# A change to a kernel

A Trainium2 kernel in Tile. Each change is traced through the code before it is run; then its result is given, and at the end why.

## The inputs

From the reference program:

~~~python
D_MODEL = 1024
BATCH = 1
SEQ = 512
DEPTH = 2
ATT_HEADS = 8
ATT_KV_GROUPS = 2
ATT_HPG = ATT_HEADS // ATT_KV_GROUPS
HEAD_DIM = 64
D_ATT = ATT_HEADS * HEAD_DIM
D_KV = ATT_KV_GROUPS * HEAD_DIM
N_BRANCH = 3
CMP_LEN = 32
CMP_STRIDE = 16
CMP_HIDDEN = 256
SLC_BLOCK = 64
SLC_TOPN = 16
WINDOW = 512
Q_BLOCK = 128
SEL_FORCE = 1.0e4
REL_BUCKETS = 32
REL_MAX_DIST = 128
GMLP_GROUPS = 4
GMLP_GROUP_DIM = 64
D_GMLP = GMLP_GROUPS * GMLP_GROUP_DIM
GMLP_CHUNK = 128
SSM_HEADS = 4
SSM_HEAD_DIM = 64
D_SSM = SSM_HEADS * SSM_HEAD_DIM
SSM_GROUPS = 2
SSM_STATE = 128
SSM_CONV = 4
SSM_CHUNK = 256
D_XBC = D_SSM + 2 * SSM_GROUPS * SSM_STATE
D_MIX = D_ATT + D_GMLP + D_SSM
D_ATT_IN = D_ATT + 6 * D_KV + ATT_HEADS * N_BRANCH
D_GMLP_IN = 2 * D_GMLP
D_SSM_IN = D_SSM + D_XBC + SSM_HEADS
D_IN = D_ATT_IN + D_GMLP_IN + D_SSM_IN
D_FF = 2816
N_SUB = 3
ALPHA = (2 * DEPTH) ** 0.25
BETA = (8 * DEPTH) ** -0.25
LN_EPS = 1e-5
kernel_name = "hybrid_nsa_gmlp_ssd_macaron_deepnorm"
~~~

The reference program's inputs, by name, type and shape:

~~~text
x: float32 [1, 512, 1024]
c: float32 [1, 1024]
rel_bias: float32 [32, 8]
ada_w: float32 [2, 1024, 9216]
ada_b: float32 [2, 9216]
ln_g: float32 [2, 3, 1024]
ln_b: float32 [2, 3, 1024]
ffn_w1: float32 [2, 2, 1024, 2816]
ffn_w3: float32 [2, 2, 1024, 2816]
ffn_w2: float32 [2, 2, 2816, 1024]
w_in: float32 [2, 1024, 2844]
w_out: float32 [2, 1024, 1024]
cmp_pe: float32 [2, 2, 32, 64]
cmp_w1: float32 [2, 2, 2048, 256]
cmp_b1: float32 [2, 2, 256]
cmp_w2: float32 [2, 2, 256, 64]
gmlp_ln_g: float32 [2, 256]
gmlp_ln_b: float32 [2, 256]
gmlp_ws: float32 [2, 4, 128, 128]
gmlp_bs: float32 [2, 4, 128]
ssm_conv_w: float32 [2, 4, 768]
ssm_conv_b: float32 [2, 768]
ssm_dt_bias: float32 [2, 4]
ssm_a_log: float32 [2, 4]
ssm_d: float32 [2, 4]
ssm_norm_g: float32 [2, 256]
~~~

## The kernel

This version passes the check below. Parts that the changes do not touch are left out, as marked.

~~~python
import math
from contextlib import ExitStack
import numpy as np
import concourse.bass as bass
import concourse.tile as tile
from concourse import mybir
from concourse._compat import with_exitstack
F32 = mybir.dt.float32
F32R = mybir.dt.float32r
AF = mybir.ActivationFunctionType
ALU = mybir.AluOpType
PSUM = bass.MemoryType.PSUM
DRAM = bass.MemoryType.DRAM
D = 1024
T = 512
DEPTH = 2
NF = 22
HF = 11
ALPHA = (2 * DEPTH) ** 0.25
EPS = 1e-5
NEG = -1.0e30
GC = 0.044715
GS = math.sqrt(2.0 / math.pi)
NTILE = 18
CA = 284
RES = 4
BLANE = 640
QORDER = (3, 2, 1, 0)
@with_exitstack
def kernel_body(ctx: ExitStack, tc: tile.TileContext, a: dict, out: bass.AP,
                             subs=((0, 0), (0, 1), (0, 2), (1, 0), (1, 1), (1, 2))):
    nc = tc.nc
    V, S, G, PE = nc.vector, nc.scalar, nc.gpsimd, nc.tensor
    const = ctx.enter_context(tc.tile_pool(name="const", bufs=1))
    wp = ctx.enter_context(tc.tile_pool(name="wp", bufs=5))
    bp = ctx.enter_context(tc.tile_pool(name="bp", bufs=8))
    sp = {k: ctx.enter_context(tc.tile_pool(name=f"sp_{k}", bufs=n))
          for k, n in (("s", 16), ("T", 5), ("P", 8), ("q", 3))}
    t4 = ctx.enter_context(tc.tile_pool(name="t4", bufs=4))
    t1 = ctx.enter_context(tc.tile_pool(name="t1", bufs=1))
    psp = {k: ctx.enter_context(tc.tile_pool(name=f"ps_{k}", bufs=n, space=PSUM))
           for k, n in (("A", 4), ("H", 2), ("O", 2))}
    dram = ctx.enter_context(tc.tile_pool(name="dram", bufs=1, space=DRAM))
    count = [0]
    def nm(s):
        count[0] += 1
        return f"{s}_{count[0]}"
    def slab(s, pool="s", dt=F32):
        return sp[pool].tile([128, 512], dt, tag=pool, name=nm(s))
    def big(s):
        return bp.tile([128, 1024], F32, tag="b", name=nm(s))
    def tiny(s, n, dt=F32):
        rot = s in ("mx", "sm", "fc", "st", "mv", "rs", "nr", "gst", "ss")
        return (t4 if rot else t1).tile([128, n], dt, tag=f"t_{s}", name=nm(s))
    def bank(k, s):
        return psp[k].tile([128, 512], F32, tag=k, name=nm(s))
    def load(dst, src):
        nc.sync.dma_start(dst, src)
    def bcast_row(src, n):
        return bass.AP(tensor=src.tensor, offset=src.offset, ap=[[0, 128], [1, n]])
    def raw_t(src, n=1024):
        raw = wp.tile([128, 1024], F32, tag="raw", name=nm("raw"), bufs=4)
        load(raw[:, :n], src)
        return raw
    def wsplit(src, n=1024, gain=None):
        raw = raw_t(src, n)
        if gain is not None:
            V.tensor_mul(raw, raw, gain)
        hi = wp.tile([128, 1024], F32R, tag="hi", name=nm("whi"))
        S.copy(hi[:, :n], raw[:, :n])
        lo = wp.tile([128, 1024], F32R, tag="lo", name=nm("wlo"))
        V.tensor_sub(lo[:, :n], raw[:, :n], hi[:, :n].bitcast(F32))
        return hi, lo
    def mm3(o, lh, ll, rh, rl, first, last):
        PE.matmul(o, lh, rh, start=first, stop=False)
        PE.matmul(o, lh, rl, start=False, stop=False)
        PE.matmul(o, ll, rh, start=False, stop=last)
    cst = const.tile([128, 512], F32, name="cst")
    load(cst, a["cst"])
    ident = cst[:, 0:128]
    tri = cst[:, 128:256]
    trio = cst[:, 128:512]
    ones = const.tile([128, 128], F32, name="ones")
    V.memset(ones, 1.0)
    ones_r = const.tile([128, 128], F32R, name="ones_r")
    V.tensor_copy(ones_r, ones)
    mhalf = const.tile([128, 8], F32, name="mhalf")
    V.memset(mhalf, -0.5)
    mrec = const.tile([128, 1], F32, name="mrec")
    V.memset(mrec, -1.0 / D)
    csil = const.tile([128, 8], F32, name="csil")
    x_sb = const.tile([128, 4, 1024], F32, name="x_sb")
    hT_hi = const.tile([128, 4, 8, 128], F32R, name="hT_hi")
    hT_lo = const.tile([128, 4, 8, 128], F32R, name="hT_lo")
# ... lines 95 to 97 left out
    S.activation(c_th, c_in, AF.Tanh, scale=0.5)
    V.scalar_tensor_tensor(c_th, c_th, 1.0, c_in, op0=ALU.add, op1=ALU.mult)
    V.tensor_scalar(csil, c_th, 0.5, None, op0=ALU.mult)
    def ada_acc(l, s, j):
        acc = big("acc")
        G.memset(acc, 0.0)
        col = (s * 3 + j) * D
        load(acc[0:1, :], a["ada_b"][l:l + 1, col:col + D])
        for k in range(8):
            raw = raw_t(a["ada_w"][l, k * 128:(k + 1) * 128, col:col + D])
            V.scalar_tensor_tensor(acc, raw, csil[:, k:k + 1], acc, op0=ALU.mult, op1=ALU.add)
            yield acc
    def ada_sum(acc, finish):
        hi = wp.tile([128, 1024], F32R, tag="hi", name=nm("ahi"))
        S.copy(hi, acc)
        lo = wp.tile([128, 1024], F32R, tag="lo", name=nm("alo"))
        V.tensor_sub(lo, acc, hi.bitcast(F32))
        for q in range(2):
            ps = bank("O", "adaps")
            sl = slice(q * 512, (q + 1) * 512)
            PE.matmul(ps, ones_r, hi[:, sl], start=True, stop=False)
            PE.matmul(ps, ones_r, lo[:, sl], start=False, stop=True)
            finish(sl, ps)
    mods = {}
    def ada_row(l, s, j):
        d = dram.tile([1, 1024], F32, tag=nm("mod"), name=nm("mod"))
        for acc in ada_acc(l, s, j):
            yield
        def keep(sl, ps):
            S.copy(acc[0:1, sl], ps[0:1, :])
        ada_sum(acc, keep)
        load(d, acc[0:1, :])
        mods[l, s, j] = d
    def mod_bcast(dst, key):
        load(dst, bcast_row(mods[key][0], 1024))
    def mod_cols(dst, key):
        src = mods[key]
        load(dst, bass.AP(tensor=src.tensor, offset=src.offset, ap=[[1, 128], [128, 8]]))
    def gate_par(l, s, P):
        g = P["G"] = big("G")
        mod_bcast(g, (l, s, 2))
        w = 1.0 if s == 1 else 0.25
        V.tensor_scalar(g, g, 1.0, w, op0=ALU.add, op1=ALU.mult)
    def norm_par(l, s, P):
        P["lg"], P["lb"] = big("lg"), big("lb")
        load(P["lg"], bcast_row(a["ln_g"][l, s], 1024))
        load(P["lb"], bcast_row(a["ln_b"][l, s], 1024))
    def next_par(l, s, nl, ns, P):
        GA = P["GA"] = big("GA")
        mod_bcast(GA, (nl, ns, 1))
        V.scalar_tensor_tensor(GA, GA, 1.0, P["lg"], op0=ALU.add, op1=ALU.mult)
        BB = P["BB"] = tiny("BB", 8)
        sc, sh = tiny("scc", 8), tiny("shc", 8)
        load(BB, a["lnb_c"][l, s])
        mod_cols(sc, (nl, ns, 1))
        mod_cols(sh, (nl, ns, 0))
        V.scalar_tensor_tensor(BB, sc, 1.0, BB, op0=ALU.add, op1=ALU.mult)
        V.tensor_add(BB, BB, sh)
    def turn(b, v, banks):
        tiles = []
        for q in range(2):
            ps = bank(banks[q], "hps")
            for i in range(4):
                k = 4 * q + i
                PE.transpose(ps[:, i * 128:(i + 1) * 128], v[:, k * 128:(k + 1) * 128], ident)
            tiles.append(ps)
        return tiles
    def spread(b, tiles, BB):
        for q in range(2):
            t = slab("hsum", "q")
            t3 = t.rearrange("p (k t) -> p k t", k=4)
            V.tensor_tensor(t3, tiles[q].rearrange("p (k t) -> p k t", k=4),
                            BB[:, 4 * q:4 * q + 4].unsqueeze(2).to_broadcast([128, 4, 128]), op=ALU.add)
            hh = hT_hi[:, b, 4 * q:4 * q + 4, :]
            S.copy(hh, t3)
            V.tensor_sub(hT_lo[:, b, 4 * q:4 * q + 4, :], t3, hh.bitcast(F32))
    def rsqrt(dst, src, scale, eps, n):
        V.tensor_scalar(dst, src, scale, eps, op0=ALU.mult, op1=ALU.add)
        G.tensor_tensor(dst, dst, mhalf[:, :n], op=ALU.pow)
    def residual(b, y, first, sums=None):
        for q in range(2):
            x = x_sb[:, b, q * 512:(q + 1) * 512]
            if first:
                V.scalar_tensor_tensor(x, x, ALPHA, y[q], op0=ALU.mult, op1=ALU.add)
            else:
                V.tensor_tensor_reduce(out=x, in0=y[q], in1=x, scale=1.0, scalar=0.0, op0=ALU.add, op1=ALU.add,
                                       accum_out=sums[:, q:q + 1])
    def post_norm(b, y, P, last, banks):
        x = x_sb[:, b, :]
        st = tiny("st", 4)
        residual(b, y, False, st)
        mv = tiny("mv", 4)
        V.scalar_tensor_tensor(mv[:, 0:1], st[:, 0:1], st[:, 1:2], mrec, op0=ALU.add, op1=ALU.mult)
        z = big("z")
        S.activation(z, x, AF.Square, bias=mv[:, 0:1], accum_out=mv[:, 1:2])
        rsqrt(mv[:, 2:3], mv[:, 1:2], 1.0 / D, EPS, 1)
        G.tensor_mul(mv[:, 3:4], mv[:, 0:1], mv[:, 2:3])
        S.activation(z, x, AF.Identity, bias=mv[:, 3:4], scale=mv[:, 2:3])
        if last:
            for q in range(2):
                sl = slice(q * 512, (q + 1) * 512)
                V.tensor_mul(x[:, sl], z[:, sl], P["lg"][:, sl])
                V.tensor_add(x[:, sl], x[:, sl], P["lb"][:, sl])
                load(out[b * 128:(b + 1) * 128, sl], x[:, sl])
            return
        v = big("v")
        V.tensor_mul(v, z, P["GA"])
        spread(b, turn(b, v, banks), P["BB"])
        V.tensor_mul(x, z, P["lg"])
        V.tensor_add(x, x, P["lb"])
    def hT(t, b0, b1, k):
        return t[:, b0:b1, k, :]
    def tok(ps, b0, b1):
        return ps.rearrange("p (b t) -> p b t", b=4)[:, b0:b1, :]
    def project(ps, w, b0=0, b1=4):
        hi, lo = w
        o = tok(ps, b0, b1)
        for k in range(8):
            sl = slice(k * 128, (k + 1) * 128)
            mm3(o, hi[:, sl], lo[:, sl], hT(hT_hi, b0, b1, k), hT(hT_lo, b0, b1, k), k == 0, k == 7)
    def ffn(l, s, P, last, bg, lead_order):
        e = s // 2
        homes = ["s"] * 16 + ["T"] * 5 + ["P"]
        def swiglu(f, h1, h3):
            th = slab("th", "q")
            S.activation(th, h1, AF.Tanh, scale=0.5)
            V.scalar_tensor_tensor(th, th, 1.0, h1, op0=ALU.add, op1=ALU.mult)
            V.tensor_mul(th, th, h3)
            i = 2 * (f % HF)
            hi, lo = slab("ghi", homes[i], F32R), slab("glo", homes[i + 1], F32R)
            S.copy(hi, th)
            V.tensor_sub(lo, th, hi.bitcast(F32))
            return hi, lo
        for half in range(2):
            fs = list(range(half * HF, (half + 1) * HF))
            g = {}
            todo = list(fs)
            if half == 0:
                lead = [todo.pop(0), todo.pop(0)]
                w = {f: (wsplit(a["w1"][l, e, f]), wsplit(a["w3"][l, e, f])) for f in lead}
                ps = {f: (bank("A", "h1"), bank("A", "h3")) for f in lead}
                for b0 in lead_order:
                    for f in lead:
                        for j in range(2):
                            project(ps[f][j], w[f][j], b0, b0 + 2)
                for f in lead:
                    g[f] = swiglu(f, *ps[f])
                    bg()
            for f in todo:
                w1, w3 = wsplit(a["w1"][l, e, f]), wsplit(a["w3"][l, e, f])
                h1, h3 = bank("A", "h1"), bank("A", "h3")
                project(h1, w1)
                project(h3, w3)
                g[f] = swiglu(f, h1, h3)
                bg()
            while "G" not in P:
                bg(True)
            homes_y = ["H", "A", "A", "O"]
            y = [[bank(homes_y[b], "y") for _ in range(2)] for b in range(4)]
            def down(f, w, b):
                ts = slice(b * 128, (b + 1) * 128)
                for q in range(2):
                    sl = slice(q * 512, (q + 1) * 512)
                    mm3(y[b][q], g[f][0][:, ts], g[f][1][:, ts], w[0][:, sl], w[1][:, sl],
                        f == fs[0], f == fs[-1])
            for f in fs[:-RES]:
                w = wsplit(a["w2"][l, e, f], gain=P["G"])
                for b in range(4):
                    down(f, w, b)
            ws = [wsplit(a["w2"][l, e, f], gain=P["G"]) for f in fs[-RES:]]
            for b in range(4):
                for f, w in zip(fs[-RES:], ws):
                    down(f, w, b)
                if half == 0:
                    residual(b, y[b], True)
                else:
                    post_norm(b, y[b], P, last, "HH")
    def make_bias():
        rb = tiny("rb", 8)
        load(rb[0:32, :], a["rel_bias"])
        V.memset(rb[32:33, :], NEG)
        oh = big("oh")
        load(oh[0:33, 0:BLANE], a["onehot"])
        row = big("row")
        for q, n in ((0, 512), (1, 128)):
            ps = bank("O", "rowps")
            PE.matmul(ps[0:8, :n], rb[0:33, :], oh[0:33, q * 512:q * 512 + n], start=True, stop=True)
            V.tensor_copy(row[0:8, q * 512:q * 512 + n], ps[0:8, :n])
        d = dram.tile([8, 128, BLANE], F32, name="lane")
        for h in range(8):
            yield
            load(d[h], row[h:h + 1, 0:BLANE].unsqueeze(1).to_broadcast([1, 128, BLANE]))
        lane.append(d)
    def gelu2(dst, src, n):
        t = slab("gl", "q")
        S.activation(t[:, :n], src, AF.Square)
        V.tensor_mul(t[:, :n], t[:, :n], src)
        V.scalar_tensor_tensor(t[:, :n], t[:, :n], GC, src, op0=ALU.mult, op1=ALU.add)
        S.activation(t[:, :n], t[:, :n], AF.Tanh, scale=GS)
        V.scalar_tensor_tensor(dst, t[:, :n], 1.0, src, op0=ALU.add, op1=ALU.mult)
    def mixer(l, P, last, lane, params):
# ... lines 299 to 313 left out
        G.affine_select(w3v, w3v, pattern=[[0, 4], [1, 128]], compare_op=ALU.is_ge, fill=0.0, base=0,
                        channel_multiplier=-1)
        wa = [wsplit(a["wA"][l, :, c * 852:c * 852 + n], n) for c, n in ((0, 852), (1, 852), (2, 568))]
        wb = [wsplit(a["wB"][l, :, c * 1024:(c + 1) * 1024]) for c in range(2)]
        dtx, gts = tiny("dtx", 16), tiny("gts", 96)
        vS, vW = slab("vS"), slab("vW")
        gv = [slab("gv"), slab("gv")]
        gmv = tiny("gmv", 8)
        for b in range(4):
            ta, tb = bank("A", "tA"), bank("A", "tB")
            for k in range(8):
                i, o = divmod(k, 3)
                sl = slice(o * CA, (o + 1) * CA)
                mm3(ta[:, :CA], hT_hi[:, b, k, :], hT_lo[:, b, k, :], wa[i][0][:, sl], wa[i][1][:, sl], k == 0, k == 7)
            for k in range(8):
                i, o = divmod(k, 4)
                sl = slice(o * 256, (o + 1) * 256)
                mm3(tb[:, :256], hT_hi[:, b, k, :], hT_lo[:, b, k, :], wb[i][0][:, sl], wb[i][1][:, sl], k == 0, k == 7)
            V.tensor_add(dtx[:, b * 4:b * 4 + 4], ta[:, 0:4], dtb)
            S.activation(gts[:, b * 24:(b + 1) * 24], ta[:, 4:28], AF.Tanh, scale=0.5)
# ... lines 334 to 340 left out
        V.tensor_scalar(gts, gts, 0.5, 0.5, op0=ALU.mult, op1=ALU.add)
        grs = tiny("grs", 4)
        rsqrt(grs, gmv.rearrange("p (b t) -> p t b", t=2)[:, 1, :], 1.0, 4 * EPS, 4)
        for b in range(4):
            dst = gv[b // 2][:, (b % 2) * 256:(b % 2 + 1) * 256]
            V.tensor_scalar(dst, dst, gmv[:, 2 * b:2 * b + 1], grs[:, b:b + 1], op0=ALU.subtract, op1=ALU.mult)
            V.tensor_mul(dst, dst, gln_g)
            V.tensor_add(dst, dst, gln_b)
        cw = tiny("cw", 30)
        V.tensor_scalar(cw, p2[:, 416:446], 0.5, None, op0=ALU.mult)
        def proj(i):
            w = wsplit(a["wS"][l, i])
            ps = bank("A", "pj")
            project(ps, w)
            return ps
        def conv(i, y):
            ps = proj(i)
            V.tensor_scalar(y, ps, cw[:, i * 4 + 3:i * 4 + 4], cw[:, 24 + i:25 + i], op0=ALU.mult, op1=ALU.add)
            for j in range(1, 4):
                V.scalar_tensor_tensor(y[:, j:], ps[:, :T - j], cw[:, i * 4 + 3 - j:i * 4 + 4 - j], y[:, j:],
                                       op0=ALU.mult, op1=ALU.add)
            th = slab("cth", "q")
            S.activation(th, y, AF.Tanh)
            V.scalar_tensor_tensor(y, th, 1.0, y, op0=ALU.add, op1=ALU.mult)
        blocks = []
        def compress_in(j):
            ps = proj(10 + j).rearrange("p (t e) -> p e t", e=2)
            Y = slab("Y", "P")
# ... lines 369 to 382 left out
        def pair(t):
            return [t[:, 0:512], t[:, 512:1024]]
# ... lines 385 to 418 left out
        S.activation(u, u, AF.Exp, scale=-1.0)
        V.tensor_scalar(r, u, 2.0, None, op0=ALU.add)
# ... lines 421 to 426 left out
        V.scalar_tensor_tensor(pl, pl, 1.0, u, op0=ALU.add, op1=ALU.mult)
        V.tensor_scalar(r, dtx, 0.0, None, op0=ALU.max)
        V.scalar_tensor_tensor(dt, pl, 2.0, r, op0=ALU.mult, op1=ALU.add)
# ... lines 430 to 441 left out
        for i in range(2):
            ps = bank("H", "xtp")
            for b in range(4):
                PE.transpose(ps[:, b * 128:(b + 1) * 128], xs[i][:, b * 128:(b + 1) * 128], ident)
            S.copy(Xt[i], ps)
        ps = bank("H", "btp")
        for g in range(2):
            for b in range(2):
                PE.transpose(ps[:, (2 * g + b) * 128:(2 * g + b + 1) * 128], Bm[g][:, b * 128:(b + 1) * 128], ident)
        Bt, St = pair(big("BtSt"))
        S.copy(Bt, ps)
        yp = [bank("O", "yp"), bank("O", "yp")]
        csL, wd = tiny("csL", 4), tiny("wd", 8)
        for c in range(2):
            for g in range(2):
                cb = bank("H", "cb")
                for j in range(2):
                    h = 2 * g + j
# ... lines 460 to 478 left out
                for j in range(2):
                    h = 2 * g + j
                    k0 = 2 * c * 4 + h
                    L = slab("L", "P")
# ... lines 483 to 538 left out
        Q = {}
        lo_half, hi_half = slice(0, 64), slice(64, 128)
        hid = None
        for i in range(4):
            ps = proj(12 + i)
            qa, qb_ = slab("qa", dt=F32R), slab("qb", dt=F32R)
            for t, r, o in ((qa, lo_half, hi_half), (qb_, hi_half, lo_half)):
                S.activation(t[r, :], ps[r, :], AF.Copy, scale=0.125)
                V.scalar_tensor_tensor(t[o, :], ps[r, :], 0.125, t[r, :].bitcast(F32),
                                       op0=ALU.mult, op1=ALU.subtract)
            Q[0, i], Q[1, i] = qa, qb_
            if hid is None:
                hid = bank("A", "hid")
            w = [raw_t(a["cw1"][l, j, :, i * 1024:(i + 1) * 1024]) for j in range(2)]
            for c in range(4):
                k = i * 4 + c
                for j in range(2):
                    PE.matmul(hid[j * 64:(j + 1) * 64, 0:256], blocks[j][:, k * 64:(k + 1) * 64],
                              w[j][:, c * 256:(c + 1) * 256], start=(k == 0), stop=(k == 15))
        K = {}
        for br in (1, 2):
            ps = proj(15 + br)
            kh = [slab("kh", dt=F32R), slab("kh", dt=F32R)]
            kl = slab("kl", dt=F32R)
            for g, r, o in ((0, lo_half, hi_half), (1, hi_half, lo_half)):
                S.copy(kh[g][r, :], ps[r, :])
                V.tensor_sub(kl[r, :], ps[r, :], kh[g][r, :].bitcast(F32))
                S.copy(kh[g][o, :], ps[r, :])
            K[br] = (kh, kl)
        hb, gl = slab("hb", "q"), slab("hg", "q")
        V.tensor_add(hb[:, 0:256], hid[:, 0:256], b1)
        gelu2(gl[:, 0:256], hb[:, 0:256], 256)
        ps = bank("A", "gtp")
        for q in range(2):
            PE.transpose(ps[:, q * 128:(q + 1) * 128], gl[:, q * 128:(q + 1) * 128], ident)
        gT = slab("gT", "q")
        S.activation(gT[:, 0:256], ps[:, 0:256], AF.Copy, scale=0.5)
        ps = bank("A", "kvc")
        for q in range(2):
            PE.matmul(ps[:, 0:64], w2k[:, q * 128:(q + 1) * 128], gT[:, q * 128:q * 128 + 64],
                      start=(q == 0), stop=(q == 1))
        for g in range(2):
            for q in range(2):
                PE.matmul(ps[0:31, 64 + g * 64:128 + g * 64], gT[:, q * 128 + 64 + g * 32:q * 128 + 95 + g * 32],
                          w2v[:, q * 64:(q + 1) * 64], start=(q == 0), stop=(q == 1))
        kch, kcl, vcm = tiny("kch", 64, F32R), tiny("kcl", 64, F32R), tiny("vcm", 128)
        S.copy(kch, ps[:, 0:64])
        V.tensor_sub(kcl, ps[:, 0:64], kch.bitcast(F32))
        S.copy(vcm[0:31, :], ps[0:31, 64:192])
        params()
        for k, o in zip((4, 5, 6, 7), og + g2):
            o3 = tok(o, 0, 4)
            hh = hT_hi[:, :, k, :]
            S.copy(hh, o3)
            V.tensor_sub(hT_lo[:, :, k, :], o3, hh.bitcast(F32))
        wo = {}
        def wout(tiles, b):
            y = []
            for q in range(2):
                y.append(bank("O", "y"))
                sl = slice(q * 512, (q + 1) * 512)
                for k in tiles:
                    w = wo[k]
                    mm3(y[q], hT_hi[:, b, k, :], hT_lo[:, b, k, :], w[0][:, sl], w[1][:, sl],
                        k == tiles[0], k == tiles[-1])
            return y
        lanes = {}
        def score(p, qb, br):
            nk = (qb + 1) * 128
            nv = 8 * qb + 7
            nn = nv if br == 0 else nk
            if p not in lanes:
                lanes[p] = []
                for g, i in heads(p):
                    t = slab("T", "T")
                    src = lane[0][g * 4 + i]
                    load(t, bass.AP(tensor=src.tensor, offset=src.offset + 127, ap=[[BLANE - 1, 128], [1, 512]]))
                    lanes[p].append(t)
            qs = slice(qb * 128, (qb + 1) * 128)
            mx, sm = tiny("mx", 4), tiny("sm", 4)
            pr = []
            for e, (g, i) in enumerate(heads(p)):
                r = (lo_half, hi_half)[g]
                if br == 0:
                    kh, kl = kch[:, g * 32:g * 32 + nv + 1], kcl[r, g * 32:g * 32 + nv + 1]
                else:
                    kh, kl = K[br][0][g][:, :nk], K[br][1][r, :nk]
                ps = bank("A", "S")
                o = ps[:, :nn + nn % 2]
                PE.matmul(o, Q[g, i][:, qs], kh, start=True, stop=False)
                PE.matmul(o, Q[g, i][r, qs], kl, start=False, stop=True)
                pt = slab("P", "P")
                c0 = 128 * (3 - qb)
                bias = lanes[p][e]
                bias = bias[:, c0 + 31:c0 + 31 + 16 * (nv - 1) + 1:16] if br == 0 else bias[:, c0:]
                m = mx[:, e:e + 1]
                V.tensor_tensor_reduce(out=pt[:, :nn], in0=ps[:, :nn], in1=bias, scale=-1.0, scalar=3.0e38,
                                       op0=ALU.add, op1=ALU.min, accum_out=m)
                if br == 0 and qb == 0:
                    V.scalar_tensor_tensor(m, m, 1.0e29, m, op0=ALU.is_lt, op1=ALU.mult)
                S.activation(pt[:, :nn], pt[:, :nn], AF.Exp, bias=m, scale=-1.0, accum_out=sm[:, e:e + 1])
                pr.append(pt)
            fc = tiny("fc", 4)
            V.tensor_scalar(fc, sm, 1e-30, None, op0=ALU.max)
            V.reciprocal(fc, fc)
            gv4 = gts[:, qb * 24:(qb + 1) * 24].rearrange("p (g i r) -> p r g i", g=2, i=4)[:, br, :, 2 * p:2 * p + 2]
            f4 = fc.rearrange("p (g i) -> p g i", g=2)
            V.tensor_tensor(f4, f4, gv4, op=ALU.mult)
            for e in range(4):
                if br == 2:
                    S.activation(pr[e][:, :nn], pr[e][:, :nn], AF.Copy, scale=fc[:, e:e + 1])
                else:
                    V.tensor_scalar(pr[e][:, :nn], pr[e][:, :nn], fc[:, e:e + 1], None, op0=ALU.mult)
            return pr
        def heads(p):
            return [(0, 2 * p), (0, 2 * p + 1), (1, 2 * p), (1, 2 * p + 1)]
        def gather(p, qb, br, pr, op):
            nv = 8 * qb + 7
            for kb in range(1 if br == 0 else qb + 1):
                n = nv if br == 0 else 128
                tp = bank("H", "tp")
                for e in range(4):
                    PE.transpose(tp[0:n, e * 128:(e + 1) * 128], pr[e][:, kb * 128:kb * 128 + n], ident)
                pt = slab("pt", "q")
                S.copy(pt[0:n, :], tp[0:n, :])
                for g, r in ((0, lo_half), (1, hi_half)):
                    if br == 0:
                        v = vcm[0:n, g * 64:(g + 1) * 64]
                    else:
                        v = (vS, vW)[br - 1][:, kb * 128 + g * 64:kb * 128 + (g + 1) * 64]
                    PE.matmul(op[r, 0:256], v, pt[0:n, g * 256:(g + 1) * 256], start=(br == 0),
                              stop=(br == 2 and kb == qb))
            if br == 2:
                o3 = op[:, 0:256].rearrange("p (i t) -> p i t", i=2)
                hh = hT_hi[:, qb, 2 * p:2 * p + 2, :]
                S.copy(hh, o3)
                V.tensor_sub(hT_lo[:, qb, 2 * p:2 * p + 2, :], o3, hh.bitcast(F32))
        units = [(p, qb, br) for p in range(2) for qb in QORDER for br in range(3)]
        later = {}
        for n, (p, qb, br) in enumerate(units):
            if br == 2:
                later.setdefault(n + 1, []).append((p, qb))
        cur = score(*units[0])
        op = None
        for n, (p, qb, br) in enumerate(units + [(2, 0, 0), (2, 0, 0)]):
            nxt = score(*units[n + 1]) if n + 1 < len(units) else None
            if n < len(units):
                if br == 0:
                    op = bank("O", "op")
                gather(p, qb, br, cur, op)
            cur = nxt
            for (pp, b) in later.get(n, []):
                if pp == 0:
                    if not wo:
                        for k in (4, 5, 6, 7):
                            wo[k] = wsplit(a["wo"][l, k], gain=P["G"])
                    residual(b, wout((4, 5, 6, 7), b), True)
                else:
                    if 0 not in wo:
                        for k in (0, 1, 2, 3):
                            wo[k] = wsplit(a["wo"][l, k], gain=P["G"])
                    post_norm(b, wout((0, 1, 2, 3), b), P, last, "OO")
    BB0 = tiny("BB", 8)
    GA0 = big("GA")
    def scale0(sl, ps):
        V.tensor_scalar(GA0[:, sl], ps, 1.0, None, op0=ALU.add)
    for acc in ada_acc(*subs[0], 1):
        pass
    ada_sum(acc, scale0)
    for b in range(4):
        load(x_sb[:, b, :], a["x"][b * 128:(b + 1) * 128, :])
    turned = []
    for b, banks in enumerate(("HH", "AA", "AA")):
        v = big("v")
        V.tensor_mul(v, x_sb[:, b, :], GA0)
        turned.append(turn(b, v, banks))
    for acc in ada_acc(*subs[0], 0):
        pass
    ps = bank("O", "shps")
    for k in range(8):
        PE.matmul(ps[:, k:k + 1], acc[:, k * 128:(k + 1) * 128], ones[:, 0:1], start=True, stop=True)
    V.tensor_copy(BB0, ps[:, 0:8])
    for b in range(3):
        spread(b, turned[b], BB0)
    v = big("v")
    V.tensor_mul(v, x_sb[:, 3, :], GA0)
    spread(3, turn(3, v, "HH"), BB0)
    lane = []
    order = []
    for n, (l, s) in enumerate(subs):
        order.append((l, s, 2))
        if n + 1 < len(subs):
            order += [(*subs[n + 1], 1), (*subs[n + 1], 0)]
    share = {0: 7, 2: 4, 3: 5}
    def need(*key):
        if key not in mods:
            for _ in ada_row(*key):
                pass
    def make_bg(n, P):
        l, s = subs[n]
        items = [k for k in order if k not in mods][:share.get(n, 0)]
        total = 9 * len(items) + (8 if n == 0 else 0)
        done = [0, 0]
        def parts():
            for key in items:
                yield from ada_row(*key)
                if key == (l, s, 2):
                    gate_par(l, s, P)
                if n + 1 < len(subs) and key == (*subs[n + 1], 0):
                    next_par(l, s, *subs[n + 1], P)
                yield
                if n == 0 and key == items[-3]:
                    yield from make_bias()
        gen = parts()
        def bg(more=False):
            done[0] += 0 if more else 1
            want = done[1] + 1 if more else min(total, done[0] * total // 20)
            while done[1] < want:
                done[1] += 1
                next(gen, None)
        return bg
    for n, (l, s) in enumerate(subs):
        last = n == len(subs) - 1
        P = {}
        def params():
            norm_par(l, s, P)
            if (l, s, 2) in mods:
                gate_par(l, s, P)
            if not last and (*subs[n + 1], 0) in mods:
                next_par(l, s, *subs[n + 1], P)
        if s == 1:
# ... lines 770 to 772 left out
            need(l, s, 2)
            if not last:
                need(*subs[n + 1], 1)
                need(*subs[n + 1], 0)
            mixer(l, P, last, lane, params)
        else:
            params()
            after_mixer = n > 0 and subs[n - 1][1] == 1
            ffn(l, s, P, last, make_bg(n, P), (2, 0) if after_mixer and QORDER[0] == 3 else (0, 2))
def _constants():
    ident = np.eye(128, dtype=np.float32)
    tri = np.triu(np.ones((128, 128), np.float32))
    cst = np.concatenate([ident, tri, np.ones((128, 128), np.float32), tri], axis=1)
    dist = 511 - np.arange(BLANE)
    n = np.maximum(dist, 0)
    large = 16 + np.floor(np.log(np.maximum(n, 1) / 16) / math.log(8) * 16 + 1e-9).astype(np.int64)
    bucket = np.where(n < 16, n, np.minimum(large, 31))
    bucket = np.where(dist < 0, 32, bucket)
    onehot = (np.arange(33)[:, None] == bucket[None, :]).astype(np.float32)
    return cst, onehot
def layout(i):
    L = DEPTH
    A = {}
# ... lines 796 to 802 left out
        A[k] = f[k]
# ... lines 804 to 808 left out
    q0, kc, vc, ks, vs, kw, vw, gt = 0, 512, 640, 768, 896, 1024, 1152, 1280
# ... lines 810 to 812 left out
    tiles = [sx + ar(t * 128, (t + 1) * 128) for t in range(6)]
# ... lines 814 to 819 left out
    ws = w[:, :, np.concatenate(tiles)].reshape(L, 8, 128, NTILE, 128)
# ... lines 821 to 827 left out
    def rep(v, n=128):
        return np.repeat(v[:, None], n, axis=1)
# ... lines 830 to 833 left out
    w2 = f["cmp_w2"].reshape(L, 2, 2, 128, 64)
    w2k = np.tile(w2[:, 0], (1, 1, 1, 2)).transpose(0, 2, 1, 3).reshape(L, 128, 256)
# ... lines 836 to 844 left out
def kernel(**inputs):
# ... lines 846 to 850 left out
    aps = {k[3:-5]: nc.dram_tensor(k, v.shape, mybir.dt.from_np(v.dtype), kind="ExternalInput").ap()
           for k, v in arrays.items()}
    out = nc.dram_tensor("out_0_dram", (T, D), F32, kind="ExternalOutput").ap()
# ... lines 854 to 858 left out
~~~

## The check

Each version is built for the chip and then run in the instruction-level simulator with its race detector on. The run must end, and the outputs must be finite and agree with the reference within bounds. A version can fail by a data race, a semaphore race, a deadlock, NaN or inf, wrong values, a read of memory that it has not written, or a refusal by the build. The simulator fills memory that was never written with NaN and refuses most reads of bytes that still belong to an earlier tile. Tile gives a tile its slot at its first write; tiles of one tag take their slots in the order in which the code first writes them, while other ready work may be reordered; a deadlock over slots is found when the kernel is built.

## Change 1, to the kernel above

~~~diff
--- before.py
+++ after.py
@@ -26,6 +26,9 @@
 RES = 4
 BLANE = 640
 QORDER = (3, 2, 1, 0)
+ACT_SCALE = ()
+AX = mybir.AxisListType
+LOOK = 1
 @with_exitstack
 def kernel_body(ctx: ExitStack, tc: tile.TileContext, a: dict, out: bass.AP,
                              subs=((0, 0), (0, 1), (0, 2), (1, 0), (1, 1), (1, 2))):
@@ -39,7 +42,7 @@
     t4 = ctx.enter_context(tc.tile_pool(name="t4", bufs=4))
     t1 = ctx.enter_context(tc.tile_pool(name="t1", bufs=1))
     psp = {k: ctx.enter_context(tc.tile_pool(name=f"ps_{k}", bufs=n, space=PSUM))
-           for k, n in (("A", 4), ("H", 2), ("O", 2))}
+           for k, n in (("S", 3), ("H", 2), ("P", 1), ("Y", 2))}
     dram = ctx.enter_context(tc.tile_pool(name="dram", bufs=1, space=DRAM))
     count = [0]
     def nm(s):
@@ -71,6 +74,16 @@
         lo = wp.tile([128, 1024], F32R, tag="lo", name=nm("wlo"))
         V.tensor_sub(lo[:, :n], raw[:, :n], hi[:, :n].bitcast(F32))
         return hi, lo
+    def wsplit_s(src, gain):
+        raw = raw_t(src)
+        V.tensor_mul(raw, raw, gain)
+        hi = [slab("wsh", dt=F32R) for _ in range(2)]
+        lo = [slab("wsl", dt=F32R) for _ in range(2)]
+        for q in range(2):
+            r = raw[:, q * 512:(q + 1) * 512]
+            S.copy(hi[q], r)
+            V.tensor_sub(lo[q], r, hi[q].bitcast(F32))
+        return hi + lo
     def mm3(o, lh, ll, rh, rl, first, last):
         PE.matmul(o, lh, rh, start=first, stop=False)
         PE.matmul(o, lh, rl, start=False, stop=False)
@@ -113,7 +126,7 @@
         lo = wp.tile([128, 1024], F32R, tag="lo", name=nm("alo"))
         V.tensor_sub(lo, acc, hi.bitcast(F32))
         for q in range(2):
-            ps = bank("O", "adaps")
+            ps = bank("Y", "adaps")
             sl = slice(q * 512, (q + 1) * 512)
             PE.matmul(ps, ones_r, hi[:, sl], start=True, stop=False)
             PE.matmul(ps, ones_r, lo[:, sl], start=False, stop=True)
@@ -166,8 +179,9 @@
         for q in range(2):
             t = slab("hsum", "q")
             t3 = t.rearrange("p (k t) -> p k t", k=4)
-            V.tensor_tensor(t3, tiles[q].rearrange("p (k t) -> p k t", k=4),
-                            BB[:, 4 * q:4 * q + 4].unsqueeze(2).to_broadcast([128, 4, 128]), op=ALU.add)
+            for i in range(4):
+                sl = slice(i * 128, (i + 1) * 128)
+                S.activation(t[:, sl], tiles[q][:, sl], AF.Identity, bias=BB[:, 4 * q + i:4 * q + i + 1])
             hh = hT_hi[:, b, 4 * q:4 * q + 4, :]
             S.copy(hh, t3)
             V.tensor_sub(hT_lo[:, b, 4 * q:4 * q + 4, :], t3, hh.bitcast(F32))
@@ -215,7 +229,7 @@
         for k in range(8):
             sl = slice(k * 128, (k + 1) * 128)
             mm3(o, hi[:, sl], lo[:, sl], hT(hT_hi, b0, b1, k), hT(hT_lo, b0, b1, k), k == 0, k == 7)
-    def ffn(l, s, P, last, bg, lead_order):
+    def ffn(l, s, P, last, bg, lead_order, params):
         e = s // 2
         homes = ["s"] * 16 + ["T"] * 5 + ["P"]
         def swiglu(f, h1, h3):
@@ -235,7 +249,7 @@
             if half == 0:
                 lead = [todo.pop(0), todo.pop(0)]
                 w = {f: (wsplit(a["w1"][l, e, f]), wsplit(a["w3"][l, e, f])) for f in lead}
-                ps = {f: (bank("A", "h1"), bank("A", "h3")) for f in lead}
+                ps = {f: (bank("S", "h1"), bank("H", "h3")) for f in lead}
                 for b0 in lead_order:
                     for f in lead:
                         for j in range(2):
@@ -243,35 +257,37 @@
                 for f in lead:
                     g[f] = swiglu(f, *ps[f])
                     bg()
+            if half == 0:
+                params()
             for f in todo:
                 w1, w3 = wsplit(a["w1"][l, e, f]), wsplit(a["w3"][l, e, f])
-                h1, h3 = bank("A", "h1"), bank("A", "h3")
+                h1, h3 = bank("S", "h1"), bank("H", "h3")
                 project(h1, w1)
                 project(h3, w3)
                 g[f] = swiglu(f, h1, h3)
                 bg()
             while "G" not in P:
                 bg(True)
-            homes_y = ["H", "A", "A", "O"]
-            y = [[bank(homes_y[b], "y") for _ in range(2)] for b in range(4)]
+            homes_y = ["YY", "HH", "SS", "SP"]
+            y = [[bank(homes_y[b][q], "y") for q in range(2)] for b in range(4)]
             def down(f, w, b):
                 ts = slice(b * 128, (b + 1) * 128)
                 for q in range(2):
                     sl = slice(q * 512, (q + 1) * 512)
-                    mm3(y[b][q], g[f][0][:, ts], g[f][1][:, ts], w[0][:, sl], w[1][:, sl],
-                        f == fs[0], f == fs[-1])
+                    wh, wl = (w[q], w[2 + q]) if len(w) == 4 else (w[0][:, sl], w[1][:, sl])
+                    mm3(y[b][q], g[f][0][:, ts], g[f][1][:, ts], wh, wl, f == fs[0], f == fs[-1])
             for f in fs[:-RES]:
                 w = wsplit(a["w2"][l, e, f], gain=P["G"])
                 for b in range(4):
                     down(f, w, b)
-            ws = [wsplit(a["w2"][l, e, f], gain=P["G"]) for f in fs[-RES:]]
+            ws = [(wsplit_s if half else wsplit)(a["w2"][l, e, f], gain=P["G"]) for f in fs[-RES:]]
             for b in range(4):
                 for f, w in zip(fs[-RES:], ws):
                     down(f, w, b)
                 if half == 0:
                     residual(b, y[b], True)
                 else:
-                    post_norm(b, y[b], P, last, "HH")
+                    post_norm(b, y[b], P, last, "YY")
     def make_bias():
         rb = tiny("rb", 8)
         load(rb[0:32, :], a["rel_bias"])
@@ -280,7 +296,7 @@
         load(oh[0:33, 0:BLANE], a["onehot"])
         row = big("row")
         for q, n in ((0, 512), (1, 128)):
-            ps = bank("O", "rowps")
+            ps = bank("Y", "rowps")
             PE.matmul(ps[0:8, :n], rb[0:33, :], oh[0:33, q * 512:q * 512 + n], start=True, stop=True)
             V.tensor_copy(row[0:8, q * 512:q * 512 + n], ps[0:8, :n])
         d = dram.tile([8, 128, BLANE], F32, name="lane")
@@ -320,7 +336,7 @@
         gv = [slab("gv"), slab("gv")]
         gmv = tiny("gmv", 8)
         for b in range(4):
-            ta, tb = bank("A", "tA"), bank("A", "tB")
+            ta, tb = bank("S", "tA"), bank("S", "tB")
             for k in range(8):
                 i, o = divmod(k, 3)
                 sl = slice(o * CA, (o + 1) * CA)
@@ -350,7 +366,7 @@
         V.tensor_scalar(cw, p2[:, 416:446], 0.5, None, op0=ALU.mult)
         def proj(i):
             w = wsplit(a["wS"][l, i])
-            ps = bank("A", "pj")
+            ps = bank("S", "pj")
             project(ps, w)
             return ps
         def conv(i, y):
@@ -450,7 +466,7 @@
                 PE.transpose(ps[:, (2 * g + b) * 128:(2 * g + b + 1) * 128], Bm[g][:, b * 128:(b + 1) * 128], ident)
         Bt, St = pair(big("BtSt"))
         S.copy(Bt, ps)
-        yp = [bank("O", "yp"), bank("O", "yp")]
+        yp = [bank("Y", "yp"), bank("Y", "yp")]
         csL, wd = tiny("csL", 4), tiny("wd", 8)
         for c in range(2):
             for g in range(2):
@@ -548,7 +564,7 @@
                                        op0=ALU.mult, op1=ALU.subtract)
             Q[0, i], Q[1, i] = qa, qb_
             if hid is None:
-                hid = bank("A", "hid")
+                hid = bank("P", "hid")
             w = [raw_t(a["cw1"][l, j, :, i * 1024:(i + 1) * 1024]) for j in range(2)]
             for c in range(4):
                 k = i * 4 + c
@@ -568,12 +584,12 @@
         hb, gl = slab("hb", "q"), slab("hg", "q")
         V.tensor_add(hb[:, 0:256], hid[:, 0:256], b1)
         gelu2(gl[:, 0:256], hb[:, 0:256], 256)
-        ps = bank("A", "gtp")
+        ps = bank("S", "gtp")
         for q in range(2):
             PE.transpose(ps[:, q * 128:(q + 1) * 128], gl[:, q * 128:(q + 1) * 128], ident)
         gT = slab("gT", "q")
         S.activation(gT[:, 0:256], ps[:, 0:256], AF.Copy, scale=0.5)
-        ps = bank("A", "kvc")
+        ps = bank("S", "kvc")
         for q in range(2):
             PE.matmul(ps[:, 0:64], w2k[:, q * 128:(q + 1) * 128], gT[:, q * 128:q * 128 + 64],
                       start=(q == 0), stop=(q == 1))
@@ -595,7 +611,7 @@
         def wout(tiles, b):
             y = []
             for q in range(2):
-                y.append(bank("O", "y"))
+                y.append(bank("Y", "y"))
                 sl = slice(q * 512, (q + 1) * 512)
                 for k in tiles:
                     w = wo[k]
@@ -603,52 +619,75 @@
                         k == tiles[0], k == tiles[-1])
             return y
         lanes = {}
+        Tc = tiny("Tc", 256)
+        def lane_load(p):
+            lanes[p] = []
+            for e, (g, i) in enumerate(heads(p)):
+                t = slab("T", "T")
+                src = lane[0][g * 4 + i]
+                load(t, bass.AP(tensor=src.tensor, offset=src.offset + 127, ap=[[BLANE - 1, 128], [1, 512]]))
+                S.copy(Tc[:, (4 * p + e) * 32:(4 * p + e + 1) * 32], t[:, 15:512:16])
+                lanes[p].append(t)
+        def factor(sm, p, qb, br):
+            V.tensor_scalar(sm, sm, 1e-30, None, op0=ALU.max)
+            V.reciprocal(sm, sm)
+            gv4 = gts[:, qb * 24:(qb + 1) * 24].rearrange("p (g i r) -> p r g i", g=2, i=4)[:, br, :, 2 * p:2 * p + 2]
+            f4 = sm.rearrange("p (g i) -> p g i", g=2)
+            V.tensor_tensor(f4, f4, gv4, op=ALU.mult)
+        def score_c(p, qb):
+            nv = 8 * qb + 7
+            qs = slice(qb * 128, (qb + 1) * 128)
+            ps = bank("S", "Sc")
+            for e, (g, i) in enumerate(heads(p)):
+                r = (lo_half, hi_half)[g]
+                o = ps[:, e * 32:e * 32 + nv + 1]
+                ks = slice(g * 32, g * 32 + nv + 1)
+                PE.matmul(o, Q[g, i][:, qs], kch[:, ks], start=True, stop=False)
+                PE.matmul(o, Q[g, i][r, qs], kcl[r, ks], start=False, stop=True)
+            pt = slab("Pc", "P")
+            p4 = pt[:, 0:128].rearrange("p (e n) -> p e n", e=4)[:, :, 0:nv]
+            s4 = ps[:, 0:128].rearrange("p (e n) -> p e n", e=4)[:, :, 0:nv]
+            t4_ = Tc[:, p * 128:(p + 1) * 128].rearrange("p (e n) -> p e n", e=4)[:, :, 25 - 8 * qb:25 - 8 * qb + nv]
+            V.tensor_tensor(p4, s4, t4_, op=ALU.add)
+            mx, sm = tiny("mx", 4), tiny("sm", 4)
+            V.tensor_reduce(out=mx, in_=p4, op=ALU.max, axis=AX.X)
+            if qb == 0:
+                V.scalar_tensor_tensor(mx, mx, -1.0e29, mx, op0=ALU.is_gt, op1=ALU.mult)
+            V.tensor_tensor(p4, p4, mx.unsqueeze(2).to_broadcast([128, 4, nv]), op=ALU.subtract)
+            S.activation(p4, p4, AF.Exp)
+            V.tensor_reduce(out=sm, in_=p4, op=ALU.add, axis=AX.X)
+            factor(sm, p, qb, 0)
+            V.tensor_tensor(p4, p4, sm.unsqueeze(2).to_broadcast([128, 4, nv]), op=ALU.mult)
+            return [pt[:, e * 32:(e + 1) * 32] for e in range(4)]
         def score(p, qb, br):
+            if p not in lanes:
+                lane_load(p)
+            if br == 0:
+                return score_c(p, qb)
             nk = (qb + 1) * 128
-            nv = 8 * qb + 7
-            nn = nv if br == 0 else nk
-            if p not in lanes:
-                lanes[p] = []
-                for g, i in heads(p):
-                    t = slab("T", "T")
-                    src = lane[0][g * 4 + i]
-                    load(t, bass.AP(tensor=src.tensor, offset=src.offset + 127, ap=[[BLANE - 1, 128], [1, 512]]))
-                    lanes[p].append(t)
+            per = max(1, 512 // nk) if nk != 384 else 1
             qs = slice(qb * 128, (qb + 1) * 128)
             mx, sm = tiny("mx", 4), tiny("sm", 4)
             pr = []
             for e, (g, i) in enumerate(heads(p)):
                 r = (lo_half, hi_half)[g]
-                if br == 0:
-                    kh, kl = kch[:, g * 32:g * 32 + nv + 1], kcl[r, g * 32:g * 32 + nv + 1]
+                if e % per == 0:
+                    ps, pt = bank("S", "S"), slab("P", "P")
+                cols = slice(e % per * nk, (e % per + 1) * nk)
+                o, w = ps[:, cols], pt[:, cols]
+                PE.matmul(o, Q[g, i][:, qs], K[br][0][g][:, :nk], start=True, stop=False)
+                PE.matmul(o, Q[g, i][r, qs], K[br][1][r, :nk], start=False, stop=True)
+                m = mx[:, e:e + 1]
+                V.tensor_tensor_reduce(out=w, in0=o, in1=lanes[p][e][:, 512 - nk:], scale=-1.0, scalar=3.0e38,
+                                       op0=ALU.add, op1=ALU.min, accum_out=m)
+                S.activation(w, w, AF.Exp, bias=m, scale=-1.0, accum_out=sm[:, e:e + 1])
+                pr.append(w)
+            factor(sm, p, qb, br)
+            for e in range(4):
+                if (br, e) in ACT_SCALE:
+                    S.activation(pr[e], pr[e], AF.Copy, scale=sm[:, e:e + 1])
                 else:
-                    kh, kl = K[br][0][g][:, :nk], K[br][1][r, :nk]
-                ps = bank("A", "S")
-                o = ps[:, :nn + nn % 2]
-                PE.matmul(o, Q[g, i][:, qs], kh, start=True, stop=False)
-                PE.matmul(o, Q[g, i][r, qs], kl, start=False, stop=True)
-                pt = slab("P", "P")
-                c0 = 128 * (3 - qb)
-                bias = lanes[p][e]
-                bias = bias[:, c0 + 31:c0 + 31 + 16 * (nv - 1) + 1:16] if br == 0 else bias[:, c0:]
-                m = mx[:, e:e + 1]
-                V.tensor_tensor_reduce(out=pt[:, :nn], in0=ps[:, :nn], in1=bias, scale=-1.0, scalar=3.0e38,
-                                       op0=ALU.add, op1=ALU.min, accum_out=m)
-                if br == 0 and qb == 0:
-                    V.scalar_tensor_tensor(m, m, 1.0e29, m, op0=ALU.is_lt, op1=ALU.mult)
-                S.activation(pt[:, :nn], pt[:, :nn], AF.Exp, bias=m, scale=-1.0, accum_out=sm[:, e:e + 1])
-                pr.append(pt)
-            fc = tiny("fc", 4)
-            V.tensor_scalar(fc, sm, 1e-30, None, op0=ALU.max)
-            V.reciprocal(fc, fc)
-            gv4 = gts[:, qb * 24:(qb + 1) * 24].rearrange("p (g i r) -> p r g i", g=2, i=4)[:, br, :, 2 * p:2 * p + 2]
-            f4 = fc.rearrange("p (g i) -> p g i", g=2)
-            V.tensor_tensor(f4, f4, gv4, op=ALU.mult)
-            for e in range(4):
-                if br == 2:
-                    S.activation(pr[e][:, :nn], pr[e][:, :nn], AF.Copy, scale=fc[:, e:e + 1])
-                else:
-                    V.tensor_scalar(pr[e][:, :nn], pr[e][:, :nn], fc[:, e:e + 1], None, op0=ALU.mult)
+                    V.tensor_scalar(pr[e], pr[e], sm[:, e:e + 1], None, op0=ALU.mult)
             return pr
         def heads(p):
             return [(0, 2 * p), (0, 2 * p + 1), (1, 2 * p), (1, 2 * p + 1)]
@@ -666,10 +705,10 @@
                         v = vcm[0:n, g * 64:(g + 1) * 64]
                     else:
                         v = (vS, vW)[br - 1][:, kb * 128 + g * 64:kb * 128 + (g + 1) * 64]
-                    PE.matmul(op[r, 0:256], v, pt[0:n, g * 256:(g + 1) * 256], start=(br == 0),
+                    PE.matmul(op[r, :], v, pt[0:n, g * 256:(g + 1) * 256], start=(br == 0),
                               stop=(br == 2 and kb == qb))
             if br == 2:
-                o3 = op[:, 0:256].rearrange("p (i t) -> p i t", i=2)
+                o3 = op.rearrange("p (i t) -> p i t", i=2)
                 hh = hT_hi[:, qb, 2 * p:2 * p + 2, :]
                 S.copy(hh, o3)
                 V.tensor_sub(hT_lo[:, qb, 2 * p:2 * p + 2, :], o3, hh.bitcast(F32))
@@ -678,15 +717,17 @@
         for n, (p, qb, br) in enumerate(units):
             if br == 2:
                 later.setdefault(n + 1, []).append((p, qb))
-        cur = score(*units[0])
+        probs = [score(*u) for u in units[:LOOK]]
         op = None
         for n, (p, qb, br) in enumerate(units + [(2, 0, 0), (2, 0, 0)]):
-            nxt = score(*units[n + 1]) if n + 1 < len(units) else None
+            if n + LOOK < len(units):
+                probs.append(score(*units[n + LOOK]))
             if n < len(units):
                 if br == 0:
-                    op = bank("O", "op")
-                gather(p, qb, br, cur, op)
-            cur = nxt
+                    if n % 6 == 0:
+                        opt = bank("P", "op")
+                    op = opt[:, (n % 6) // 3 * 256:(n % 6) // 3 * 256 + 256]
+                gather(p, qb, br, probs[n], op)
             for (pp, b) in later.get(n, []):
                 if pp == 0:
                     if not wo:
@@ -697,7 +738,7 @@
                     if 0 not in wo:
                         for k in (0, 1, 2, 3):
                             wo[k] = wsplit(a["wo"][l, k], gain=P["G"])
-                    post_norm(b, wout((0, 1, 2, 3), b), P, last, "OO")
+                    post_norm(b, wout((0, 1, 2, 3), b), P, last, "YY")
     BB0 = tiny("BB", 8)
     GA0 = big("GA")
     def scale0(sl, ps):
@@ -705,24 +746,17 @@
     for acc in ada_acc(*subs[0], 1):
         pass
     ada_sum(acc, scale0)
-    for b in range(4):
-        load(x_sb[:, b, :], a["x"][b * 128:(b + 1) * 128, :])
-    turned = []
-    for b, banks in enumerate(("HH", "AA", "AA")):
-        v = big("v")
-        V.tensor_mul(v, x_sb[:, b, :], GA0)
-        turned.append(turn(b, v, banks))
     for acc in ada_acc(*subs[0], 0):
         pass
-    ps = bank("O", "shps")
+    ps = bank("P", "shps")
     for k in range(8):
         PE.matmul(ps[:, k:k + 1], acc[:, k * 128:(k + 1) * 128], ones[:, 0:1], start=True, stop=True)
     V.tensor_copy(BB0, ps[:, 0:8])
-    for b in range(3):
-        spread(b, turned[b], BB0)
-    v = big("v")
-    V.tensor_mul(v, x_sb[:, 3, :], GA0)
-    spread(3, turn(3, v, "HH"), BB0)
+    for b in range(4):
+        load(x_sb[:, b, :], a["x"][b * 128:(b + 1) * 128, :])
+        v = big("v")
+        V.tensor_mul(v, x_sb[:, b, :], GA0)
+        spread(b, turn(b, v, ("YY", "HH", "SS", "YY")[b]), BB0)
     lane = []
     order = []
     for n, (l, s) in enumerate(subs):
@@ -776,9 +810,8 @@
                 need(*subs[n + 1], 0)
             mixer(l, P, last, lane, params)
         else:
-            params()
             after_mixer = n > 0 and subs[n - 1][1] == 1
-            ffn(l, s, P, last, make_bg(n, P), (2, 0) if after_mixer and QORDER[0] == 3 else (0, 2))
+            ffn(l, s, P, last, make_bg(n, P), (2, 0) if after_mixer and QORDER[0] == 3 else (0, 2), params)
 def _constants():
     ident = np.eye(128, dtype=np.float32)
     tri = np.triu(np.ones((128, 128), np.float32))
~~~

### Trace

1. The diff in order:
- New names `ACT_SCALE`, `AX`, `LOOK`.
- PSUM pools go from A4/H2/O2 to S3/H2/P1/Y2, eight banks both ways.
- `wsplit_s` puts weight halves in four `s` slabs.
- `adaps`, `rowps`, `yp` and `wout` move to Y; `tA`, `tB`, `pj`, `gtp` and `kvc` to S; `hid` to P.
- `spread` adds BB on ScalarE, per 128 columns.
- `ffn` calls `params` after the lead pair; h1/h3 use S/H; y uses YY, HH, SS, SP; half 1's last four weights use `wsplit_s`.
- The mixer gains `Tc`, `lane_load`, `factor` and `score_c`; `score` packs heads into one bank; `op` becomes half of a P bank.
- The prologue is reordered, with `shps` in P.

2. Left-out lines cannot be checked for `bank("A")` or `bank("O")`, nor can the mixer's hidden small tiles. No guess is made about them.

3. PSUM in `ffn`. The lead pair takes S,H,S,H: two of three S and both H. The y tiles take Y2, H2, S2, then S1 and P1: eight banks, all open through half the down loop. Does anything else claim a bank meanwhile? `bg` is called only before the y tiles, including `while "G" not in P`. `post_norm(..., "YY")` turns b=0 after `residual` has read y[0], which holds both Y banks; for b=1..3 the earlier turn has been read by `spread`. Half 1's h1 needs S, freed by half 0's residuals. The bank count holds.

4. `wsplit_s` slots. In half 1 the g tiles use `homes`: f%11 = 0..7 fill all 16 `s` slots, 8..10 use five T and one P. `fs[:-RES]` is f%11 = 0..6, whose downs free 14 slots. The four calls write 4×4 = 16 slabs, so the last two (`hi[1]`, `lo[1]` of f%11=10) need two of the slots that g[7] and ws[0] hold. Is that a cycle? g[7] is last read by `down(7, b=3)`, while code order puts `down(10, b=0)` before `down(7, b=1)`. In strict PE code order, `down(10, b=0)` at q=1 would wait for a slab that waits for `down(7, b=3)`.

5. The cycle exists only if PE must keep code order. `down(7, b)` for b=1..3 reads g[7] and ws[0], whose four slabs fit in the freed 14, and adds to y[b], banks already opened by fs[0]. None needs `down(10, 0)` or its residual. Tile fixes the first-write order within a tag and lets other ready work move ahead, so these matmuls can issue while the last pair waits, freeing g[7]. Per y bank the start stays with fs[0] and the stop with fs[-1]. The wait resolves, though it rests on reordering; this is the tightest place.

6. Are `params` late for `bg`? `next_par` needs `P["lg"]`. Before `params`, two `bg` calls run: n=0 takes 71·2//20 = 7 steps, n=2 takes 36·2//20 = 3, n=3 takes 45·2//20 = 4. The earliest `next_par` is n=3's first item, (1,1,0), on step 9. `gate_par` for n=0 also comes on step 9, so `params` does not see a key that `bg` is about to handle. No missing key and no double gate.

7. `spread`: column block i of tile q is k = 4q+i, bias `BB[:, 4q+i]`. ScalarE may read PSUM, and it computes func(scale·in+bias) with a per-partition bias. Same sum as before; `S.copy(hh, t3)` reads all 512 written columns.

8. `Tc` indices. `t[:, 15:512:16]` gives 15..511, 32 values. The old bias column was 128(3−qb)+31+16k, which is 15+16(25−8qb+k). The new slice starts at 25−8qb and has nv = 8qb+7 entries, so it ends at 32 for each qb. p=0 writes columns 0..127 and p=1 128..255, each before its own `score_c`. T has five slots; the p=1 loads come at unit 12, after p=0's last score has been coded.

9. `score_c` arithmetic. Matmul widths are nv+1 = 8..32, even. Four groups share one bank; each start clears bits over the bank's written quadrants, but each group's two matmuls finish before the next start, and the Trainium skill's PSUM page says that only bits are cleared, not data. For qb=0 a fully masked row has mx = −1e30, `is_gt` −1e29 gives 0, so mx becomes 0. Exp gives 0, the sum is floored at 1e-30, its reciprocal 1e30 times 0 is 0: finite. Other rows subtract the true maximum. `tensor_reduce` runs along the free axis, which VectorE supports. Columns nv..31 of `pt` are unwritten, but `gather` reads `pr[e][:, 0:nv]`.

10. `score` for br≥1: nk=128 packs four, 256 two, 384 and 512 one. Bias from 512−nk equals 128(3−qb). Can PE write head e+1 while VectorE reads head e in that bank? Tile serializes two engines in one bank of one tensor. `sm` is fully written before `factor`, and per-head scales follow it.

11. `op` halves. n=0 takes columns 0..255, n=3 takes 256..511, n=6 a new tile. At n=3 `start=(br == 0)` clears bits for the bank, including half 0. Is half 0 still accumulating? Its last matmul is at n=2; PE pairs keep queue order, and n=2's matmuls depend on earlier `tp` and `pt` tiles of their rings than n=3's. Half 0's data then survives for `S.copy(hh, o3)`. Quadrants 0-63 and 64-127 are separate regions. At n=6 the single P slot waits for both copies from n=5; `hid` was read long before by `hb`.

12. Remaining places. `probs` with LOOK=1 reproduces cur/nxt; P needs about eight slabs for two scores, and there are eight. The prologue loads x before its multiply and turns through YY, HH, SS, YY after `BB0` is written from `shps`. The visible SBUF pools (wp 56, bp 32, sp 64, const about 51 KiB) come to about 203 of roughly 208 KiB; `Tc` adds 1 KiB and `fc` returns 128 B. The left-out small tiles prevent an exact total, so that risk stays open.

13. No fault is established in the printed lines. The riskiest new access is the last `wsplit_s` pair waiting on `down(7, b=3)`, closed by `down(7, b)` being ready for every b on already opened y banks. Next is the unseen SBUF remainder. The forecast is a pass, with the slot wait and space as the main doubts.

Verdict before the run: it passes the check (chance of passing: 72 in 100).

### Result

The version failed with a data race.

~~~text
PsumBankConflict: PSUM bank conflict (core 0): PE WRITE(Sc_764_4508) and the earlier PE WRITE(Sc_764_4508) both use PSUM bank 2, partitions 0-31, and nothing orders them: the earlier instruction is PE instruction #2559 and engine PE is only synchronized with PE instructions through #2545. PSUM collision: two Tensor Engine matmuls from different row tiles (stationary operands at SBUF partitions 0 and 64, tiling mode 64x128) write the same PSUM bank quadrant (partitions 0-127 and 0-127) without ordering. The PE array runs different row tiles of one tiling mode concurrently; on trn2 this is NRT error 1004 (PSUM_COLLISION) at 4 or more fp32 columns per matmul and silently wrong sums at 1-2 columns.
Prior Instruction I-4512 :  PE Matmult out=[dt.float32@Sc_764_4508_set+32:[[512, 128], [1, 32]]] in=[dt.float32r@kcl_750_4464_set:[[64, 64], [1, 32]], dt.float32r@qa_709_4246_set+384:[[512, 64], [1, 128]]] start_tensor_calc=False stop_tensor_calc=True tile_size=(64, 128) tile_position=(0, 0) 
Current Instruction I-4514 :  PE Matmult out=[dt.float32@Sc_764_4508_set+64:[[512, 128], [1, 32]]] in=[dt.float32r@kcl_750_4464_set+4128:[[64, 64], [1, 32]], dt.float32r@qb_701_4197_set+33152:[[512, 64], [1, 128]]] start_tensor_calc=False stop_tensor_calc=True tile_size=(64, 128) tile_position=(64, 0) 
~~~

## Trying a fix

The message names two TensorE writes to the tile `Sc_764_4508` in bank 2. The prior one, at +32, reads `kcl` and `qa` from partition 0; the current one, at +64, reads them from partition 64. In `score_c` with qb=3, nv+1 is 32, so these are the `kcl[r, ks]` matmuls of e=1 (g=0) and e=2 (g=1). Both contract 64 rows, in row tiles 0 and 64 of one tiling mode, which the detector treats as running concurrently. Queue order does not separate them for the detector. The change's shared `ps = bank("S", "Sc")` set this off; previously each head had a bank. `score` repeats it at nk=128, where `per` is 4. A repair must give each row tile its own bank. Two heads of one g may still share, which preserves the packing and needs no zero-padded operands.

~~~diff
--- before.py
+++ after.py
@@ -638,16 +638,18 @@
             nv = 8 * qb + 7
             qs = slice(qb * 128, (qb + 1) * 128)
-            ps = bank("S", "Sc")
+            pt = slab("Pc", "P")
+            p4 = pt[:, 0:128].rearrange("p (e n) -> p e n", e=4)[:, :, 0:nv]
+            banks = [bank("S", "Sc") for _ in range(2)]
             for e, (g, i) in enumerate(heads(p)):
                 r = (lo_half, hi_half)[g]
-                o = ps[:, e * 32:e * 32 + nv + 1]
+                c = e % 2 * 32
+                o = banks[g][:, c:c + nv + 1]
                 ks = slice(g * 32, g * 32 + nv + 1)
                 PE.matmul(o, Q[g, i][:, qs], kch[:, ks], start=True, stop=False)
                 PE.matmul(o, Q[g, i][r, qs], kcl[r, ks], start=False, stop=True)
-            pt = slab("Pc", "P")
-            p4 = pt[:, 0:128].rearrange("p (e n) -> p e n", e=4)[:, :, 0:nv]
-            s4 = ps[:, 0:128].rearrange("p (e n) -> p e n", e=4)[:, :, 0:nv]
             t4_ = Tc[:, p * 128:(p + 1) * 128].rearrange("p (e n) -> p e n", e=4)[:, :, 25 - 8 * qb:25 - 8 * qb + nv]
-            V.tensor_tensor(p4, s4, t4_, op=ALU.add)
+            for g in range(2):
+                s4 = banks[g][:, 0:64].rearrange("p (e n) -> p e n", e=2)[:, :, 0:nv]
+                V.tensor_tensor(p4[:, 2 * g:2 * g + 2, :], s4, t4_[:, 2 * g:2 * g + 2, :], op=ALU.add)
             mx, sm = tiny("mx", 4), tiny("sm", 4)
             V.tensor_reduce(out=mx, in_=p4, op=ALU.max, axis=AX.X)
@@ -666,5 +668,5 @@
                 return score_c(p, qb)
             nk = (qb + 1) * 128
-            per = max(1, 512 // nk) if nk != 384 else 1
+            per = min(2, 512 // nk)
             qs = slice(qb * 128, (qb + 1) * 128)
             mx, sm = tiny("mx", 4), tiny("sm", 4)
~~~

Every packed score bank now holds heads of one g, so its 64-row matmuls all use one row tile. `per` becomes 2, 2, 1, 1 for nk = 128, 256, 384, 512. `score_c` takes two of three S banks, both freed by the adds, and `score` at nk=128 takes two P slabs, below the four used at nk=512. SBUF pools keep their sizes. The remaining risk is a later fault, hidden so far, in the packed `op` bank or the second sublayer's weights. Chance of passing: 84 in 100.

The patched version passed the check.

The pass confirms both patched places together; the `per` hunk was not tested alone, and the patched version was not run on a chip. It cures the fault but gives up four-head packing: `score_c` takes two of three S banks and two adds. The cause says the current matmul reads "them"; it reads `kcl` and `qb_`, not `qa`. "must give each row tile its own bank" overstates: ordering, or one row tile throughout, also serves.

## Why change 1 failed

The Trainium skill's PSUM page gives the rule: two TensorE writes from different row tiles of one tiling mode must not be in one bank × quadrant at the same time, disjoint columns included, and software must order them. Before the change `ps = bank("A", "S")` was taken per head, so each bank saw one half-height row tile.

The page measures such collisions as error 1004 or wrong sums. Here e=2's full-height matmul comes between the pair in code order; whether that separates them on a chip is not settled.

The trace in hindsight. Step 9 went wrong. It said "each group's two matmuls finish before the next start" and tested only the cleared bits. Completion was assumed from code order, and the partitions in `kcl[r, ks]` were never followed to a row tile, although `r = (lo_half, hi_half)[g]` was printed.

Step 10 missed the same fault in `score` at nk=128. Its question concerned PE against VectorE, never PE against PE. Step 13 then wrongly concluded that the printed lines establish no fault, and named the slot wait as the riskiest access.

The slot wait of steps 4 and 5 and the space doubt of step 12 rest on lines that the repair leaves alone, and the patched version passed.

To carry over. When a change packs several matmul outputs into one PSUM bank, list each stationary operand's start partition and height: two different row tiles of one tiling mode in one bank × quadrant need explicit ordering, even at disjoint columns.
